# A change to a kernel

A Trainium2 kernel in raw Bass. Each change is traced through the code before it is run; then its result is given, and at the end why.

## The inputs

From the reference program:

~~~python
D_MODEL = 1024
BATCH = 1
SEQ = 512
DEPTH = 1
DEC_BATCH = 8
DEC_SEQ = 1
PAST_LEN = 2048
PAGE_SIZE = 128
N_Q_HEADS = 8
N_KV_HEADS = 2
Q_PER_KV = N_Q_HEADS // N_KV_HEADS
HEAD_DIM = 64
WINDOW = 128
Q_BLOCK = 128
N_BUCKETS = 32
MAX_DISTANCE = 128
N_DELTA_HEADS = 4
DK = 128
DV = 128
CONV_W = 4
CHUNK = 64
N_KEYS = 128
N_EXPERTS = N_KEYS * N_KEYS
PEER_HEADS = 8
PEER_KEY_DIM = 256
PEER_HALF = PEER_KEY_DIM // 2
PEER_TOPK = 16
PEER_BLOCK = 256
RMS_EPS = 1e-6
N_ADA = 6
ATTN_Q_W = N_Q_HEADS * HEAD_DIM
ATTN_KV_W = N_KV_HEADS * HEAD_DIM
DELTA_QK_W = N_DELTA_HEADS * DK
DELTA_V_W = N_DELTA_HEADS * DV
CONV_DIM = 2 * DELTA_QK_W + DELTA_V_W
IN_WIDTHS = (ATTN_Q_W, ATTN_KV_W, ATTN_KV_W, CONV_DIM, N_DELTA_HEADS, N_DELTA_HEADS, DELTA_V_W, D_MODEL, D_MODEL)
IN_W = sum(IN_WIDTHS)
kernel_name = 'hybrid_swa_gdn_peer_step'
~~~

The reference program's inputs, by name, type and shape:

~~~text
x_prompt: float32 [1, 512, 1024]
x_sample: float32 [8, 1, 1024]
cache_swa_k: float32 [1, 8, 128, 2, 64]
cache_swa_v: float32 [1, 8, 128, 2, 64]
state_conv: float32 [1, 8, 3, 1536]
state_delta: float32 [1, 8, 4, 128, 128]
c_prompt: float32 [1, 1024]
c_sample: float32 [8, 1024]
rel_bias: float32 [32, 8]
w_ada: float32 [1, 1024, 6144]
b_ada: float32 [1, 6144]
g_pre_mix: float32 [1, 1024]
g_post_mix: float32 [1, 1024]
g_pre_ffn: float32 [1, 1024]
g_post_ffn: float32 [1, 1024]
w_in: float32 [1, 1024, 4872]
attn_sinks: float32 [1, 8]
w_conv: float32 [1, 4, 1536]
a_log: float32 [1, 4]
dt_bias: float32 [1, 4]
delta_norm: float32 [1, 128]
w_att_out: float32 [1, 512, 1024]
w_delta_out: float32 [1, 512, 1024]
w_out: float32 [1, 1024, 1024]
w_query: float32 [1, 1024, 2048]
sub_keys: float32 [1, 2, 128, 128]
expert_u: float32 [1, 16384, 1024]
expert_v: float32 [1, 16384, 1024]
~~~

## The kernel

This version passes the check below. Parts that the changes do not touch are left out, as marked.

~~~python
from contextlib import ExitStack
from collections import namedtuple
import numpy as np
import concourse.bass as bass
from concourse import mybir
ALU = mybir.AluOpType
ACT = mybir.ActivationFunctionType
AX = mybir.AxisListType
F32 = mybir.dt.float32
U32 = mybir.dt.uint32
P = 128
D = 1024
KT = D // P
SEQ = 512
NT = SEQ // P
NB = 8
TOK = SEQ + NB
CUT = SEQ // 2
PARTS = ((0, CUT), (CUT, TOK))
HQ, HD = 8, 64
HG = 4
DH = 4
# ... lines 23 to 25 left out
PH = 8
# ... lines 27 to 29 left out
NQ = 4
EPS = 1e-6
NEG = -1e30
B_ADA1, B_CONV, B_Q, B_Z, B_GA, B_GB, B_ADA2, B_ATT, B_OD, B_QRY = 16, 12, 4, 4, 8, 8, 32, 4, 4, 16
# ... lines 34 to 38 left out
NCOND = 1 + NB
CHUNK = 4
class Steps:
    def __init__(self, eng, own):
        self.eng, self.own, self.n = eng, own, {}
    def __call__(self, ins, sem=None):
        sem = self.own if sem is None else sem
        ins.then_inc(sem, 1)
        self.n[sem.name] = self.n.get(sem.name, 0) + 1
        self.eng.wait_ge(sem, self.n[sem.name])
class Ring:
    def __init__(self, eng, banks, full, free):
        self.eng, self.banks, self.full, self.free, self.n = eng, banks, full, free, 0
    def to_fill(self):
        if self.n >= len(self.banks):
            self.eng.wait_ge(self.free, self.n - len(self.banks) + 1)
        self.n += 1
        return self.banks[(self.n - 1) % len(self.banks)]
    def to_read(self):
        self.eng.wait_ge(self.full, self.n + 1)
        self.n += 1
        return self.banks[(self.n - 1) % len(self.banks)]
def build(nc, I, O):
    with ExitStack() as ctx:
        def sb(name, shape, dt=F32):
            return ctx.enter_context(nc.sbuf_tensor(name, shape, dt))
        def sem(name):
            return ctx.enter_context(nc.semaphore(name))
# ... lines 67 to 80 left out
        X0, HT0, WB0, CT0, KV0, QT0, Z0, GA0, GB0, R0, E0 = (
            0, 5120, 9280, 13376, 19616, 23712, 25792, 27872, 32032, 36192, 44384)
        def at(lo, *shape):
            v = arena[:, lo:lo + int(np.prod(shape))]
            if len(shape) == 2:
                v = v.rearrange("p (a b) -> p a b", b=shape[1])
            if len(shape) == 3:
                v = v.rearrange("p (a b c) -> p a b c", b=shape[1], c=shape[2])
# ... lines 89 to 95 stand in the diff
        qT = at(QT0, 4, TOK)
        zT = at(Z0, DH, TOK)
        gaT, gbT = at(GA0, KT, TOK), at(GB0, KT, TOK)
        junk = at(GA0, D)
        rnb = at(R0, 2, TOK)
        bias = at(R0, HQ, 256)
        wnat = at(R0 + 2048, KT, NAT_W)
# ... lines 103 to 111 left out
        odT = at(HT0 + 4 * TOK, DH, TOK)
# ... lines 113 to 124 left out
        v_g1, v_s2, v_a2 = (at(E0 + D * i, D) for i in range(3))
        s_g1, s_s2, s_a2 = at(Z0, D)[0:NB], at(GB0, D)[0:NB], at(GB0 + D, D)[0:NB]
        v_g2, s_g2 = at(Z0, D), at(HT0 + 4 * TOK, D)[0:NB]
        h2_all = [at(QT0, D), at(HT0 + 4 * TOK, D), at(HT0 + 4 * TOK + D, D), at(Z0 + D, D), at(GB0 + 8 * (SEQ - P + NB), D)]
# ... lines 129 to 134 left out
        rep = [at(R0 + D * j, D) for j in range(NQ)]
# ... lines 136 to 148 left out
        t2 = at(HIT0, D)
# ... lines 150 to 155 left out
        ssx, rstd, eps, eps128 = sm(0, 8), sm(8, 8), sm(16, 1), sm(17, 1)
# ... lines 157 to 166 left out
        gel = sm(278, 8).rearrange("p (a j) -> p a j", j=NQ)
        svv = sm(318, 32)
        dbank = [ctx.enter_context(nc.psum_tensor(f"dbank{i}", [P, 512], F32)) for i in range(4)]
        abank = [ctx.enter_context(nc.psum_tensor(f"abank{i}", [P, 512], F32)) for i in range(2)]
        fsum = [ctx.enter_context(nc.psum_tensor(f"fsum{i}", [P, 512], F32)) for i in range(2)]
        names = """dring_full dring_free aring_full aring_free w_used consts_in cols_in cT_in x_in wnat_in bias_in
            cst_in keyc_in valc_in sdel_in wfirst_in0 wfirst_in1 wfirst_in2 wlater_in0 wlater_in1 xr0_in xr_in skt_in silu_c ss_ready rms_ready rstd_ready xn_ready hT_ready
# ... lines 174 to 185 stand in the diff
        COL = [t * P for t in range(NT)] + [SEQ]
        def tcols(t):
            return slice(COL[t], COL[t] + ROWS[t])
        UNITS = [(t, h) for t in range(NT - 1) for h in range(PH)] + [(NT, 0)] + [(NT - 1, h) for h in range(PH)]
        TICKS = [(u, t, h, k) for u, (t, h) in enumerate(UNITS) for k in range(8 if t < NT else 4)]
        ORDER = [0, 1, 2, NT, NT - 1]
        LATER = [NT, 1, 2, 3]
# ... lines 193 to 198 left out
                return TICKS[i - behind][1]
            return None
        def unit_of(t, h):
            return UNITS.index((t, h))
# ... lines 203 to 236 stand in the diff
        @block.gpsimd
        def _(pool):
            step = Steps(pool, s.pool_step)
            def row(lo, n):
                return bass.AP(tensor=I["rows"].tensor, offset=lo, ap=[[0, NCOND], [1, n]])
            pool.dma_start(cT[:, :, :], I["cT"]).then_inc(s.cT_in, 16)
            pool.dma_start(x_t[:, 0:NT, :], I["x"].rearrange("(t p) d -> p t d", p=P)).then_inc(s.x_in, 16)
            pool.dma_start(x_t[0:NB, NT, :], I["xs"]).then_inc(s.x_in, 16)
            pool.dma_start(consts[:, :], I["consts"]).then_inc(s.consts_in, 16)
            pool.dma_start(brow1, row(0, 2 * D)).then_inc(s.rows_in, 16)
            pool.dma_start(grow, row(6 * D, 4 * D)).then_inc(s.rows_in, 16)
            pool.dma_start(onehot[:, :], I["onehot"]).then_inc(s.consts_in, 16)
            pool.dma_start(cols[:, :], I["cols"]).then_inc(s.cols_in, 16)
            pool.dma_start(relx[0:32, :], I["rel"]).then_inc(s.cols_in, 16)
            pool.dma_start(cst, I["cst"]).then_inc(s.cst_in, 16)
            pool.wait_ge(s.hT_ready, 1)
            pool.dma_start(brow2, row(2 * D, 4 * D)).then_inc(s.brow_in, 16)
            pool.dma_start(wnat, I["wnat"]).then_inc(s.wnat_in, 16)
            pool.dma_start(skt[:, :, :], I["skt"]).then_inc(s.skt_in, 16)
# ... lines 256 to 259 left out
            for c0, cache, win, last in ((0, "kc", "ks", "kp"), (P, "vc", "vs", "vp")):
                pool.dma_start(O[win][:, 0:WIN - 1, :], I[cache][:, 1:WIN, :]).then_inc(s.out_k, 16)
# ... lines 262 to 267 left out
            pool.dma_start(I["skew"], bext[:, :].unsqueeze(1).to_broadcast([HQ, P, 384])).then_inc(s.ext_out, 16)
# ... lines 269 to 272 left out
            pool.wait_ge(s.mrows_ready, 8)
            pool.dma_start(I["mod"], mrow2).then_inc(s.mod_out, 16)
            pool.wait_ge(s.mod_out, 16)
            pool.dma_start(sdel, I["sdel"]).then_inc(s.sdel_in, 16)
            pool.wait_ge(s.sd_ready, 1)
# ... lines 278 to 302 left out
        def _(act):
            step = Steps(act, s.act_step)
            aring = Ring(act, abank, s.aring_full, s.aring_free)
            A = act.activation
            def empty(dst, cols_from=slice(0, 512), rows=slice(0, P), func=ACT.Copy, **kw):
                b = aring.to_read()
                src = b[rows, cols_from]
                if len(dst.shape) == 3:
                    src = src.rearrange("p (a q) -> p a q", q=dst.shape[2])
                step(A(dst, src, func, **kw), s.aring_free)
# ... lines 313 to 353 left out
            for m in range(2 * DH):
                if m >= 2:
                    act.wait_ge(s.l2_done, m - 1)
                for lo, hi in PARTS:
                    empty(rnb[:, m % 2, lo:hi], slice(0, hi - lo), func=ACT.Sqrt,
                          bias=eps128 if m < DH else eps, scale=float(P) if m < DH else 1.0)
                act.sem_inc(s.rn_ready, 1)
# ... lines 361 to 368 left out
            for blk in range(NT):
# ... lines 370 to 378 left out
                act.sem_inc(s.probT_ready, 1)
# ... lines 380 to 383 left out
            act.sem_inc(s.kTs_ready, 1)
            empty(ex, slice(0, 48), func=ACT.Exp)
            act.sem_inc(s.ex_ready, 1)
# ... lines 387 to 389 left out
            for ch in range(NT):
                if ch == 2:
                    b = aring.to_read()
                    step(A(attT[:, :, SEQ:TOK], b[:, 0:32].rearrange("p (b g) -> p g b", g=HG), ACT.Copy), s.aring_free)
                    act.sem_inc(s.att_done, 1)
# ... lines 395 to 398 left out
                act.sem_inc(s.E_ready, 1)
            act.wait_ge(s.out_small, 64)
            for lv in range(1, 7):
                for ch in range(NT):
                    empty(A2[:, ch, :])
                    act.sem_inc(s.a2_ready, 1)
                if lv == 1:
                    b = aring.to_read()
                    step(A(sdv[0], b[:, 0:32], ACT.Exp))
                    step(A(sdv[1], b[:, 32:64], ACT.Copy), s.aring_free)
                    act.sem_inc(s.sa_ready, 1)
                if lv == 3:
                    empty(sdv[2], slice(0, 32), func=ACT.Sqrt, bias=eps, scale=1.0 / P)
                    act.sem_inc(s.sa_ready, 1)
# ... lines 413 to 434 stand in the diff
                step(A(rstd[r, 7:8], ssx[r, 7:8], ACT.Sqrt, bias=eps[r, :], scale=1.0 / D), s.fr_ready)
            def turned(t):
                if t == NT:
                    empty(h2T[1][:, :, SEQ - P:], slice(0, KT * NB))
                else:
                    for g in range(2):
                        empty(h2T[t > 0][:, 4 * g:4 * g + 4, max(t - 1, 0) * P:max(t, 1) * P])
                act.sem_inc(s.h2T_ready, 1)
            def first_query(m):
                empty(qry0[:, m, :], slice(0, P))
                act.sem_inc(s.qry_ready, 1)
            def query(m):
                b = aring.to_read()
                step(A(qryL[m // PH][:, m % PH, :], b[:, 0:TOK - P], ACT.Copy))
                step(A(qs[:, m % 2, NB * (m // 2):NB * (m // 2) + NB], b[:, SEQ - P:TOK - P], ACT.Copy), s.aring_free)
                act.sem_inc(s.qry_ready, 1)
            def scores(t, g):
                if t:
                    act.wait_ge(s.eg_ready, unit_of(t - 1, 2 * g + 1) + 1)
                empty(sc[:, g * 512:(g + 1) * 512])
                act.sem_inc(s.sc_ready, 1)
            def best_exp(u):
                r = slice(0, P if UNITS[u][0] < NT else PH * NB)
                act.wait_ge(s.best_ready, u + 1)
                A(gexp[r, :], best[r, :], ACT.Exp, bias=nbest[r, :], accum_out=gsum[r, :]).then_inc(s.gexp_ready, 1)
            def select(u):
                if u >= 2:
                    act.wait_ge(s.cur_ready, u - 1)
                    act.wait_ge(s.E4g_ready, u - 1)
# ... lines 464 to 491 stand in the diff
                    for g in range(2):
                        empty(h2sb[:, g * 512:(g + 1) * 512])
                    act.sem_inc(s.h2sb_ready, 1)
# ... lines 495 to 513 stand in the diff
                    best_exp(u + 2)
                if k == 0:
                    act.wait_ge(s.E4g_ready, u + 1)
                for j in (2 * (k % 2), 2 * (k % 2) + 1):
                    q = n // NQ
# ... lines 519 to 526 left out
                    A(S[:, q % 2, j, 0:wide], E4g[:, u % 2, c0:c0 + wide], ACT.Copy, scale=gel[:, q % 2, j:j + 1]).then_inc(s.diag_ready, 1)
# ... lines 528 to 534 left out
                if last_tick(i):
                    r = rows(t)
                    act.wait_ge(s.y_ready, ORDER.index(t))
                    act.wait_ge(ring_used[(n - 1) % SLOTS], (n - 1) // SLOTS + 1)
                    for g in range(2):
                        step(A(t1[r, g * 512:(g + 1) * 512], fsum[g][r, :], ACT.Copy))
# ... lines 541 to 547 stand in the diff
            dring = Ring(pe, dbank, s.dring_full, s.dring_free)
            aring = Ring(pe, abank, s.aring_full, s.aring_free)
            stream = [0]
            def mm(out, lhsT, rhs, first=True, last=True):
                return pe.matmul(out, lhsT, rhs, start=first, stop=last)
            def weights():
                n = USED.index(stream[0])
                pe.wait_ge(w_full[PLACE[n]], 16 * loads(n))
                stream[0] += 1
                return wplace[PLACE[n]].rearrange("p (k m) -> p k m", m=P)
            def block_before_used(ins):
                if stream[0] > 1:
                    ins.then_inc(s.w_used, 1)
# ... lines 561 to 570 left out
            def modulation(blocks):
                for _ in range(blocks):
                    at_, half = divmod(mod_at[0] % (4 * CHUNK), 2)
# ... lines 574 to 583 left out
                    if at_ == KT - 1 and half == 1:
                        last.then_inc(s.dring_full, 1)
# ... lines 586 to 588 left out
            pe.wait_ge(s.mrow_ready, 4)
# ... lines 590 to 592 left out
            last.then_inc(s.dring_full, 1)
            pe.wait_ge(s.xn_ready, NT + 1)
            for k in range(KT):
# ... lines 596 to 598 left out
                last.then_inc(s.dring_full, 1)
# ... lines 600 to 602 left out
            last.then_inc(s.dring_full, 1)
            pe.wait_ge(s.hT_ready, KT + 1)
# ... lines 605 to 741 left out
            for lv in range(1, 7):
# ... lines 743 to 750 left out
                if lv == 1:
                    pe.wait_ge(s.sg_ready, 1)
                    b = aring.to_fill()
                    mm(b[:, 0:64], consts[0:NB, C_ONE:C_ONE + P], sgx[0:NB, :]).then_inc(s.aring_full, 1)
# ... lines 755 to 760 left out
                    last.then_inc(s.dring_full, 1)
                if lv == 2:
                    pe.wait_ge(s.sp_ready, 1)
                    b = dring.to_fill()
                    mm(b[:, 0:32], ones, sdv[5]).then_inc(s.dring_full, 1)
# ... lines 766 to 768 left out
                    last.then_inc(s.dring_full, 1)
                if lv == 3:
                    pe.wait_ge(s.sn_ready, 1)
# ... lines 772 to 774 left out
                    last.then_inc(s.dring_full, 1)
                    pe.wait_ge(s.sn_ready, 2)
                    b = aring.to_fill()
                    mm(b[:, 0:32], ones, sdv[10]).then_inc(s.aring_full, 1)
# ... lines 779 to 784 left out
                for ch in range(NT):
                    pe.wait_ge(s.a2_ready, NT * (lv - 1) + ch + 1)
                    for left, right in ((Tc, A2), (A2, Tc)) if lv < 6 else ((Tc, A2),):
# ... lines 788 to 791 left out
                        last.then_inc(s.dring_full, 1)
            pe.wait_ge(s.wt_ready, NT * 7)
            def outputs(ch):
                pe.wait_ge(s.on_ready, ch + 1)
# ... lines 796 to 801 left out
            def first_deltas():
                pe.wait_ge(s.od_done, 1)
                for m in range(B_OD):
                    pe.wait_ge(w_full[PLACE[N_OD + m]], 16 * loads(N_OD + m))
                    w = wplace[PLACE[N_OD + m]].rearrange("p (k m) -> p k m", m=P)
                    if m % 2 == 0:
                        b = dring.to_fill()
                    for c in range(2):
                        for k in range(4):
# ... lines 811 to 828 stand in the diff
                    w = wfirst[e % 3]
                else:
                    pe.wait_ge((s.wlater_in0, s.wlater_in1)[e % 2], 16 * (e // 2 + 1))
                    w = wlater[e % 2]
                b = aring.to_fill()
                for k in range(KT):
                    last = mm(b[rows(t), 0:256], gaT[:, k, tcols(t)], w[:, k, :], k == 0, k == KT - 1)
                last.then_inc(s.aring_full, 1)
            for ch in range(NT):
                here = slice(ch * P, (ch + 1) * P)
                pe.wait_ge(s.S_ready, ch + 1)
                per_head(dring, s.dring_full, lambda h: ct[:, DH + h, here], delta)
                per_head(aring, s.aring_full, lambda h: ct[:, h, here], delta)
# ... lines 842 to 859 stand in the diff
                if t == NT:
                    b = aring.to_fill()
                    for k in range(KT):
                        last = pe.transpose(b[:, k * NB:(k + 1) * NB], h2_all[NT][0:NB, k * P:(k + 1) * P], consts[0:NB, 0:NB])
# ... lines 864 to 867 left out
            def first_query():
                project(h2T[0], ((0, P),))
            def query():
                project(h2T[1], ((0, TOK - P),))
            def scores(t, g):
                pe.wait_ge(s.qry_ready, 4 * g + 4 + (2 * PH if t else 0))
                b = aring.to_fill()
                for e in range(4):
                    m = 4 * g + e
                    q = qry0[:, m, :] if t == 0 else qryL[m // PH][:, m % PH, (t - 1) * P:t * P]
                    last = mm(b[:, e * P:(e + 1) * P], q, skt[:, m % 2, :])
                last.then_inc(s.aring_full, 1)
            def select(u):
                pe.wait_ge(s.eg_ready, u + 1)
# ... lines 882 to 892 left out
            def replicate(t):
                for j in range(NQ):
                    for g in range(2):
                        b = aring.to_fill()
                        for k in range(4):
                            last = pe.matmul(b[32 * k:32 * k + 32, :], ident[:, 32 * j:32 * j + 32], h2_all[t][:, g * 512:(g + 1) * 512],
                                             start=True, stop=True, skip_group_check=True)
# ... lines 900 to 908 stand in the diff
                    pe.wait_ge(s.merged_ready, KT)
# ... lines 910 to 916 stand in the diff
                    scores(*scores_at(i))
                if t == 1 and h == 5 and k == 2:
                    for g in range(2):
                        b = aring.to_fill()
                        mm(b[:, :], consts[0:NB, C_8P:C_8P + P], h2_all[NT][0:NB, g * 512:(g + 1) * 512]).then_inc(s.aring_full, 1)
                if t == 1 and h == 7 and k == 4:
                    pe.wait_ge(s.qry_ready, 4 * PH)
                    b = aring.to_fill()
# ... lines 925 to 942 stand in the diff
                if first_tick(i) and i:
                    pe.wait_ge(s.f_out, ORDER.index(t))
                n += 2
                for e in range(2):
                    for n_ in range(n - 2, n):
                        j = n_ % NQ
# ... lines 949 to 965 left out
        def _(sp):
            def load(n):
                if PLACE[n] in PLACE[:n]:
                    sp.wait_ge(s.w_used, USED[n - 1 - PLACE[:n][::-1].index(PLACE[n])] + 1)
                fetch(n)
            def fetch(n):
                sp.dma_start(wplace[PLACE[n]], I["wstream"][STREAM[n]]).then_inc(w_full[PLACE[n]], 16)
            def first_quarter(e):
                sp.dma_start(wfirst[e % 3], I["wout"][:, :, e * 256:(e + 1) * 256]).then_inc((s.wfirst_in0, s.wfirst_in1, s.wfirst_in2)[e % 3], 16)
            def later_quarter(e):
                sp.dma_start(wlater[e % 2], I["wout"][:, :, e * 256:(e + 1) * 256]).then_inc((s.wlater_in0, s.wlater_in1)[e % 2], 16)
            for n in range(N_QRY):
                load(n)
            sp.wait_ge(s.wt_ready, NT * 7)
            for e in range(3):
                first_quarter(e)
            sp.wait_ge(s.mg_ready, NT)
            sp.wait_ge(s.E_ready, NT)
            sp.dma_start(x_t[:, 0, :], I["x"][0:P, :]).then_inc(s.xr0_in, 16)
            sp.wait_ge(s.sd_ready, 1)
            for i, v in enumerate((v_g1, v_s2, v_a2)):
# ... lines 987 to 995 stand in the diff
                sp.dma_start(v, I["mod"][1:NCOND, i * D:(i + 1) * D]).then_inc(s.smod_in, 16)
            sp.wait_ge(s.sc_ready, 4)
            later_quarter(1)
            sp.wait_ge(s.out_deltas, 16)
            sp.dma_start(x_t[:, 1:NT, :], I["x"][P:SEQ, :].rearrange("(t p) d -> p t d", p=P)).then_inc(s.xr_in, 16)
            sp.dma_start(x_t[0:NB, NT, :], I["xs"]).then_inc(s.xr_in, 16)
            for e in range(2):
                sp.wait_ge(s.mx_ready, 4 + NT * (e + 1))
                later_quarter(2 + e)
            for e in range(2):
# ... lines 1006 to 1015 stand in the diff
                    sp.dma_start(s_g2, I["mod"][1:NCOND, 3 * D:4 * D]).then_inc(s.sg2_in, 16)
                sp.wait_ge(s.y_ready, n + 1)
                out = O["yp"][t * P:(t + 1) * P, :] if t < NT else O["ys"]
                sp.dma_start(out, x_t[rows(t), t, :]).then_inc(s.out_y, 16)
            sp.wait_ge(s.out_y, 16 * (NT + 1))
        @block.vector
        def _(dve):
            step = Steps(dve, s.dve_step)
            dring = Ring(dve, dbank, s.dring_full, s.dring_free)
            TT, TS, STT, TTR = dve.tensor_tensor, dve.tensor_scalar, dve.scalar_tensor_tensor, dve.tensor_tensor_reduce
            copy, recip = dve.tensor_copy, dve.reciprocal
# ... lines 1027 to 1045 left out
            def modulation(c):
# ... lines 1047 to 1059 left out
                if gain is None:
                    dve.sem_inc(done, 1)
# ... lines 1062 to 1064 left out
            dve.wait_ge(s.rows_in, 32)
# ... lines 1066 to 1069 left out
            for k in range(KT):
                b = dring.to_read()
                step(TS(hT[:, k, 0:SEQ], b[:, :], adaT[:, KT + k, 0:1], adaT[:, k, 0:1], ALU.mult, ALU.add), s.dring_free)
                dve.sem_inc(s.hT_ready, 1)
# ... lines 1074 to 1205 left out
            def sampled(lv):
# ... lines 1207 to 1225 left out
                if lv == 4:
                    dve.wait_ge(s.sa_ready, 2)
# ... lines 1228 to 1247 left out
            for lv in range(7):
# ... lines 1249 to 1252 left out
                for ch in range(NT):
# ... lines 1254 to 1263 left out
                    dve.sem_inc(s.wt_ready, 1)
# ... lines 1265 to 1267 left out
            def gated(ch):
                here = slice(ch * P, (ch + 1) * P)
                b = dring.to_read()
                step(STT(odT[:, :, here], three(b[:, :]), cols[:, K_DN:K_DN + 1], zT[:, :, here], ALU.mult, ALU.mult), s.dring_free)
                dve.sem_inc(s.od_done, 1)
            def first_deltas():
                for m in range(2):
                    b = dring.to_read()
# ... lines 1276 to 1286 stand in the diff
                b = dring.to_read()
                step(TT(three(R), three(b[:, :]), bc(nbeg[:, cs], 2, P), ALU.mult), s.dring_free)
                step(TT(R, R, vb[:, ch, :], ALU.add), s.r_ready)
                if ch:
# ... lines 1291 to 1298 stand in the diff
                b = dring.to_read()
                step(TT(delta[:, :], delta[:, :], b[:, :], ALU.add), s.dring_free)
                dve.sem_inc(s.S_ready, 1)
                b = dring.to_read()
# ... lines 1303 to 1344 stand in the diff
            def did(key, ins):
                ins.then_inc(s.dve_step, 1)
                step.n[s.dve_step.name] += 1
                done_at[key] = step.n[s.dve_step.name]
            def sixteen(chains, part):
                for key, val, idx, src, spare_ in chains:
# ... lines 1351 to 1368 left out
            def search(u, piece):
                t, h = UNITS[u]
                r = slice(0, P if t < NT else PH * NB)
                if piece < 2:
                    if piece == 0:
                        if t < NT:
                            dve.wait_ge(s.sc_ready, 4 * t + h // 2 + 1)
                        else:
                            dve.wait_ge(s.scs_ready, 1)
                        if u:
                            dve.wait_ge(s.eg_ready, u)
# ... lines 1380 to 1387 left out
                if piece == 3:
                    sixteen(whole, 1)
                    TS(nbest[r, :], best[r, 0:1], -1.0, None, ALU.mult).then_inc(s.best_ready, 1)
# ... lines 1391 to 1396 left out
                if piece == 4:
# ... lines 1398 to 1402 left out
                    dve.wait_ge(s.gexp_ready, u + 1)
# ... lines 1404 to 1411 left out
                    TS(pick[r, 1, :], gexp[r, :], gsum[r, 0:1], None, ALU.mult).then_inc(s.eg_ready, 1)
            def gate_pattern(u):
                dve.wait_ge(s.egs_ready, u + 1)
                if u >= 2:
                    dve.wait_ge(s.diag_ready, 2 * [x[0] for x in TICKS].index(u - 1))
# ... lines 1417 to 1423 left out
            def square_sum(t):
                r = rows(t)
                dve.wait_ge(s.f_out, ORDER.index(t) + 1)
                TTR(t2[r, :], t1[r, :], t1[r, :], 1.0, 0.0, ALU.mult, ALU.add, ssx[r, 7:8]).then_inc(s.fs_ready, 1)
                dve.wait_ge(s.fs_ready, ORDER.index(t) + 1)
            def finish(t):
                r = rows(t)
                if t == NT:
                    dve.wait_ge(s.sg2_in, 16)
                else:
                    dve.wait_ge(s.g2_in, 16)
                g2 = v_g2[r, :] if t < NT else s_g2
                dve.wait_ge(s.fr_ready, ORDER.index(t) + 1)
# ... lines 1437 to 1457 stand in the diff
            gate_pattern(0)
            n = 0
            for i, (u, t, h, k) in enumerate(TICKS):
                if t == NT and k == 0:
                    dve.wait_ge(s.h2sb_ready, 1)
                for j in (2 * (k % 2), 2 * (k % 2) + 1):
                    if t < NT and h == 0 and k < 2:
                        dve.wait_ge(s.rep_ready, 8 * t + 2 * j + 2)
                    if n >= 2 * NQ:
                        dve.wait_ge(s.gelu_done, n - 2 * NQ + 1)
                    dve.wait_ge(ring_in[n % SLOTS], 16 * (n // SLOTS + 1))
                    uh = ring[n % SLOTS][:, 0:D]
                    TTR(uh, uh, rep[j] if t < NT else h2sb, 1.0, 0.0, ALU.mult, ALU.add,
                        dot[:, n // NQ % 2, j:j + 1]).then_inc(s.dots_done, 1)
# ... lines 1472 to 1496 left out
        before, behind = counts[i] if i < len(counts) else (0, 0)
# ... lines 1498 to 1540 left out
def kernel(**inputs):
# ... lines 1542 to 1546 left out
    ins = {k: nc.dram_tensor("in_" + k, v.shape, F32, kind="ExternalInput").ap() for k, v in arrays.items()}
    ins["skew"] = nc.dram_tensor("skew", (HQ, P, 384), F32, kind="Internal").ap()
    ins["mod"] = nc.dram_tensor("mod", (NCOND, 4 * D), F32, kind="Internal").ap()
# ... lines 1550 to 1560 left out
~~~

## The check

Each version is built for the chip and then run in the instruction-level simulator with its race detector on. The run must end, and the outputs must be finite and agree with the reference within bounds. A version can fail by a data race, a semaphore race, a deadlock, NaN or inf, wrong values, a read of memory that it has not written, or a refusal by the build. The simulator fills memory that was never written with NaN and refuses most reads of bytes that still belong to an earlier tile.

## Change 1, to the kernel above

~~~diff
--- before.py
+++ after.py
@@ -89,7 +89,7 @@
             return v
         x_t = at(X0, NT + 1, D)
         hT = at(HT0, KT, TOK)
-        wplace = [at(WB0 + D * i, D) for i in range(4)] + [at(E0 + 2408, D)]
+        wplace = [at(WB0 + D * i, D) for i in range(4)] + [at(E0 + 2408, D)] + [at(R0 + D * i, D) for i in range(4)]
         brow1, brow2 = at(GA0 + 2 * D, 2 * D)[0:NCOND], at(GB0, 4 * D)[0:NCOND]
         grow, mrow1, mrow2 = at(KV0, 4 * D)[0:NCOND], at(Z0, 2 * D)[0:NCOND], at(X0, 4 * D)[0:NCOND]
         ct = at(CT0, CT_N, TOK)
@@ -174,12 +174,12 @@
             conv_in conv_out silu_out sq_ready rn_ready l2_done nat_ready rels_ready qT_ready kT_ready ext_ready ext_out
             gx_ready beta_ready g_ready nm_ready exp_done prob_ready probT_ready att_done lt_ready kTs_ready
             ex_ready  mg_ready E_ready L_ready lm_ready a2_ready wt_ready S_ready r_ready vn_ready qs_ready
-            o_ready orms_ready on_ready od_done sg_ready sa_ready sp_ready sn_ready vd_ready sd_ready ods_done merged0_ready merged_ready rows_in brow_in mrow_ready mrows_ready mod_out mod_in smod_in
-            g2_in sg2_in mx_ready ms_ready mr_ready fs_ready fr_ready h2_ready h2T_ready qry_ready  sc_ready scs_ready best_ready gexp_ready eg_ready
+            o_ready orms_ready on_ready od_done sg_ready sa_ready sp_ready sn_ready vd_ready sd_ready ods_done xs_ready merged0_ready merged_ready rows_in brow_in mrow_ready mrows_ready mod_out mod_in smod_in
+            g2_in sg2_in mx_ready mr_ready fs_ready fr_ready h2_ready h2T_ready qry_ready  sc_ready scs_ready best_ready gexp_ready eg_ready
             egs_ready cur_ready E4g_ready rep_ready h2sb_ready dots_done gelu_done diag_ready f_out y_ready
             out_small out_k out_delta out_deltas out_y dve_step act_step pool_step""".split()
         s = namedtuple("Semaphores", names)(*(sem(n) for n in names))
-        w_full = [sem(f"w_full{i}") for i in range(5)]
+        w_full = [sem(f"w_full{i}") for i in range(9)]
         ring_in = [sem(f"ring_in{i}") for i in range(SLOTS)]
         ring_used = [sem(f"ring_used{i}") for i in range(SLOTS)]
         ROWS = [P] * NT + [NB]
@@ -203,34 +203,39 @@
         def rows(t):
             return slice(0, P if t < NT else NB)
         SC_AT = {2: 0, 3: 1, 4: 2, 6: 3}
-        Q_FIRST, MIX_FROM, RES_FROM, Q_FROM = 2, 6, 22, 34
-        SQUARE = {0: (0, 1), 5: (2, 3)}
-        NORMAL = {1: 0, 3: 1, 6: 2, 8: 3}
-        SECOND = {2: 0, 4: 1, 7: 2, 9: 3}
-        TURN = {RES_FROM + 3: 0, RES_FROM + 5: 1, RES_FROM + 8: 2, RES_FROM + 10: 3}
-        def first_queries(i):
-            return range(8 + 2 * (i - Q_FIRST), 10 + 2 * (i - Q_FIRST)) if Q_FIRST <= i < Q_FIRST + 4 else ()
+        OD_FROM, Q_FIRST, MIX_FROM, Q_FROM = 0, 8, 16, 40
+        NORMAL = {30: 0, 31: 1, 33: 2, 35: 3}
+        SECOND = {32: 0, 34: 1, 36: 2, 37: 3}
+        TURN = {34: 0, 36: 1, 38: 2, 39: 3}
+        QUERY = {Q_FROM + (2 * m if m < 4 else 8 + 3 * (m - 4)): m for m in range(2 * PH)}
         def mix_at(i):
             return divmod(i - MIX_FROM, NT) if MIX_FROM <= i < MIX_FROM + 4 * NT else None
-        def query_at(i):
-            return (i - Q_FROM) // 2 if Q_FROM <= i < Q_FROM + 4 * PH and (i - Q_FROM) % 2 == 0 else None
         def scores_at(i):
             u, t, h, k = TICKS[i]
-            if i in (Q_FIRST + 1, Q_FIRST + 3):
-                return 0, 2 + (i - Q_FIRST) // 2
-            if Q_FROM < i <= Q_FROM + 4 * PH and (i - Q_FROM) % 8 == 7:
-                return 1, (i - Q_FROM) // 8
+            if i in (Q_FIRST + 3, Q_FIRST + 7):
+                return 0, 2 + (i - Q_FIRST) // 4
+            if QUERY.get(i - 1, 0) % 4 == 3:
+                return 1, QUERY[i - 1] // 4
             if 1 <= t < NT - 1 and k == 4 and h in SC_AT:
                 return t + 1, SC_AT[h]
             return None
+        MEANS = []
+        for i in range(64):
+            if mix_at(i) and mix_at(i)[0] == 3:
+                MEANS.append(("n", mix_at(i)[1]))
+            if i in NORMAL:
+                MEANS.append(("x", NORMAL[i]))
+        def mean_at(kind, n):
+            return 3 + MEANS.index((kind, n))
         N_BR = B_ADA1 + B_CONV + B_Q + B_Z + B_GA + B_GB + B_ADA2
         N_OD = N_BR + B_ATT
         N_QRY = N_OD + B_OD
         N_AGAIN = N_QRY + B_QRY
         N_AHEAD = N_BR - 4
-        PLACE = ([n % 5 if n < N_AHEAD else n % 4 for n in range(N_QRY)] + [0, 1] * 4 + [2, 0, 1, 3] * 2 + [0, 1, 2, 3] * 4)
+        PLACE = ([n % 5 if n < N_AHEAD else n % 4 for n in range(N_QRY)] + [5, 6, 7, 8] * 2 + [0, 1, 2, 3] * 6)
         STREAM = list(range(N_AGAIN)) + list(range(N_QRY, N_AGAIN))
-        USED = list(range(N_OD + 2)) + [N_QRY + 6, N_QRY + 7] + [N_OD + 2 + m for m in range(8)] + list(range(N_QRY + 8, N_AGAIN + B_QRY))
+        USED = (list(range(N_OD)) + [N_QRY + 5 + m for m in range(B_OD)] + [N_OD + 1 + m for m in range(8)]
+                + list(range(N_QRY + 9, N_AGAIN + B_QRY + 1)))
         def loads(n):
             return PLACE[:n + 1].count(PLACE[n])
         block = ctx.enter_context(nc.Block())
@@ -413,22 +418,27 @@
             def mixed(t, e):
                 empty(h2_all[t][rows(t), e * 256:(e + 1) * 256], slice(0, 256), rows(t))
                 act.sem_inc(s.mx_ready, 1)
+            def means(t, src, junk_):
+                r = rows(t)
+                step(A(junk_[r, :], src[r, :], ACT.Square, accum_out=ssx[r, t:t + 1]))
+                step(A(rstd[r, t:t + 1], ssx[r, t:t + 1], ACT.Sqrt, bias=eps[r, :], scale=1.0 / D), s.mr_ready)
             for ch in range(NT):
                 empty(E1[:, 1, :])
                 act.sem_inc(s.qs_ready, 1)
-                if ch == NT - 1:
-                    for e in range(4):
-                        mixed(0, e)
                 empty(E2[:, 0, :])
                 act.sem_inc(s.vn_ready, 1)
+                if ch == 2:
+                    mixed(0, 0)
+                    mixed(0, 1)
+                if ch == 3:
+                    act.wait_ge(s.xs_ready, 1)
+                    means(0, x_t[:, 0, :], t2)
                 act.wait_ge(s.o_ready, ch + 1)
                 step(A(rms4, rms4, ACT.Sqrt, bias=eps, scale=1.0 / P), s.orms_ready)
-            roots = [0]
-            def root(t):
-                r = rows(t)
-                roots[0] += 1
-                act.wait_ge(s.ms_ready, roots[0])
-                step(A(rstd[r, t:t + 1], ssx[r, t:t + 1], ACT.Sqrt, bias=eps[r, :], scale=1.0 / D), s.mr_ready)
+                if ch == 2:
+                    mixed(0, 2)
+                    mixed(0, 3)
+                    means(0, h2_all[0], t2)
             def root_f(t):
                 r = rows(t)
                 act.wait_ge(s.fs_ready, ORDER.index(t) + 1)
@@ -464,28 +474,28 @@
                 wide = 32 if UNITS[u][0] < NT else 16
                 empty(egs[:, u % 2, 0:wide], slice(0, wide))
                 act.sem_inc(s.egs_ready, 1)
-            def replicate():
-                for j in range(NQ):
-                    for g in range(2):
-                        empty(rep[j][:, g * 512:(g + 1) * 512])
-                        act.sem_inc(s.rep_ready, 1)
+            def replicate(j):
+                for g in range(2):
+                    empty(rep[j][:, g * 512:(g + 1) * 512])
+                    act.sem_inc(s.rep_ready, 1)
             def woven(i):
                 if i < 0 or i >= len(TICKS):
                     return
                 u, t, h, k = TICKS[i]
-                for m in first_queries(i):
-                    first_query(m)
+                if Q_FIRST <= i < Q_FIRST + PH:
+                    first_query(i)
                 if mix_at(i):
                     e, n = mix_at(i)
                     mixed(LATER[n], e)
-                for at_ in (SQUARE.get(i - RES_FROM), NORMAL.get(i - RES_FROM)):
-                    if at_ is not None:
-                        for n in at_ if isinstance(at_, tuple) else (at_,):
-                            root(LATER[n])
+                    if e == 3:
+                        means(LATER[n], h2_all[LATER[n]], at(GB0 + 2 * D, D))
+                if i in NORMAL:
+                    act.wait_ge(s.xs_ready, NORMAL[i] + 2)
+                    means(LATER[NORMAL[i]], x_t[:, LATER[NORMAL[i]], :], at(GB0 + 2 * D, D) if NORMAL[i] < 2 else at(GA0, D))
                 if i in TURN:
                     turned(LATER[TURN[i]])
-                if query_at(i) is not None:
-                    query(query_at(i))
+                if i in QUERY:
+                    query(QUERY[i])
                 if scores_at(i):
                     scores(*scores_at(i))
                 if t == 1 and h == 5 and k == 2:
@@ -495,19 +505,21 @@
                 if t == 1 and h == 7 and k == 4:
                     empty(scs[0:PH * NB, :, :], slice(0, 2 * NKEY), slice(0, PH * NB))
                     act.sem_inc(s.scs_ready, 1)
-            root(0)
-            root(0)
             act.wait_ge(s.out_deltas, 16)
             turned(0)
             for m in range(8):
+                if m == 4:
+                    scores(0, 0)
+                if m == 6:
+                    best_exp(0)
                 first_query(m)
-                if m % 4 == 3:
-                    scores(0, m // 4)
             act.wait_ge(s.out_delta, 16)
-            best_exp(0)
             select(0)
-            best_exp(1)
-            replicate()
+            scores(0, 1)
+            for j in range(NQ):
+                if j == 2:
+                    best_exp(1)
+                replicate(j)
             n = 0
             for i, (u, t, h, k) in enumerate(TICKS):
                 if u + 2 < len(UNITS) and k == (4 if t < NT else 3):
@@ -541,7 +553,8 @@
                     act.sem_inc(s.f_out, 1)
                     if t < NT - 1:
                         woven(i)
-                        replicate()
+                        for j in range(NQ):
+                            replicate(j)
             root_f(NT - 1)
         @block.tensor
         def _(pe):
@@ -811,18 +824,20 @@
                             c0 = P * (2 * (m % 2) + c)
                             last = mm(b[:, c0:c0 + P], w[:, 4 * c + k, :], odT[:, k, 0:P], k == 0, k == 3)
                             if m + c + k == 0:
-                                last.then_inc(s.w_used, 1)
+                                block_before_used(last)
                     if m % 2:
                         last.then_inc(s.dring_full, 1)
-            def other_deltas(first):
-                w = weights()
-                for c in range(2):
-                    b = dring.to_fill()
-                    for k in range(4):
-                        last = mm(b[:, 0:TOK - P], w[:, 4 * c + k, :], odT[:, k, P:TOK], k == 0, k == 3)
-                        if not first and c == 0 and k == 0:
-                            block_before_used(last)
-                    last.then_inc(s.dring_full, 1)
+                stream[0] += 1
+            held = [None]
+            def other_deltas(c):
+                if c % 2 == 0:
+                    held[0] = weights()
+                b = dring.to_fill()
+                for k in range(4):
+                    last = mm(b[:, 0:TOK - P], held[0][:, 4 * (c % 2) + k, :], odT[:, k, P:TOK], k == 0, k == 3)
+                    if c % 2 == 0 and k == 0:
+                        block_before_used(last)
+                last.then_inc(s.dring_full, 1)
             def mix(t, e):
                 if t == 0:
                     pe.wait_ge((s.wfirst_in0, s.wfirst_in1, s.wfirst_in2)[e % 3], 16 * (e // 3 + 1))
@@ -842,18 +857,21 @@
                 if ch:
                     outputs(ch - 1)
                 pe.wait_ge(s.r_ready, ch + 1)
-                if ch == NT - 1:
-                    pe.wait_ge(s.merged0_ready, 1)
-                    for e in range(4):
-                        mix(0, e)
                 per_head(aring, s.aring_full, lambda h: Wc[:, ch, h * P:(h + 1) * P], E1[:, 0, :])
                 if ch == 0:
                     sample_state(3)
+                if ch == 1:
+                    first_deltas()
                 if ch == 2:
-                    first_deltas()
+                    pe.wait_ge(s.merged0_ready, 1)
+                    mix(0, 0)
+                    mix(0, 1)
                 pe.wait_ge(s.vn_ready, ch + 1)
                 per_head(dring, s.dring_full, lambda h: kdec[:, ch, h * P:(h + 1) * P], E2[:, 0, :])
                 per_head(dring, s.dring_full, lambda h: ATc[:, ch, h * P:(h + 1) * P], E2[:, 0, :])
+                if ch == 2:
+                    mix(0, 2)
+                    mix(0, 3)
             outputs(NT - 1)
             def turned(t):
                 pe.wait_ge(s.h2_ready, [0, *LATER].index(t) + 1)
@@ -900,9 +918,12 @@
                         last.then_inc(s.aring_full, 1)
             def woven(i):
                 u, t, h, k = TICKS[i]
-                if i < 2:
-                    other_deltas(False)
-                for m in first_queries(i):
+                if OD_FROM <= i < OD_FROM + KT:
+                    if i == OD_FROM:
+                        pe.wait_ge(s.od_done, NT)
+                        pe.wait_ge(s.ods_done, 1)
+                    other_deltas(i - OD_FROM)
+                if Q_FIRST <= i < Q_FIRST + PH:
                     first_query()
                 if mix_at(i):
                     e, n = mix_at(i)
@@ -910,7 +931,7 @@
                     mix(LATER[n], e)
                 if i in TURN:
                     turned(LATER[TURN[i]])
-                if query_at(i) is not None:
+                if i in QUERY:
                     pe.wait_ge(s.h2T_ready, NT + 1)
                     query()
                 if scores_at(i):
@@ -925,18 +946,15 @@
                     for e in range(2):
                         last = mm(b[0:PH * NB, e * P:(e + 1) * P], qs[:, e, :], skt[:, e, :])
                     last.then_inc(s.aring_full, 1)
-            pe.wait_ge(s.od_done, NT)
-            pe.wait_ge(s.ods_done, 1)
-            other_deltas(True)
-            other_deltas(False)
             turned(0)
             pe.wait_ge(s.h2T_ready, 1)
             pe.wait_ge(s.skt_in, 16)
             for m in range(8):
+                if m == 4:
+                    scores(0, 0)
                 first_query()
-                if m % 4 == 3:
-                    scores(0, m // 4)
             select(0)
+            scores(0, 1)
             replicate(0)
             n = 0
             for i, (u, t, h, k) in enumerate(TICKS):
@@ -987,9 +1005,10 @@
                 sp.dma_start(v, bass.AP(tensor=I["mod"].tensor, offset=i * D, ap=[[0, P], [1, D]])).then_inc(s.mod_in, 16)
             sp.wait_ge(s.mx_ready, 1)
             first_quarter(3)
+            sp.wait_ge(s.mx_ready, 4)
             for n in range(N_QRY, N_AGAIN):
                 load(n)
-            sp.wait_ge(s.w_used, USED[N_AGAIN - 2] + 1)
+            sp.wait_ge(s.w_used, USED[N_AGAIN - 3] + 1)
             later_quarter(0)
             sp.wait_ge(s.merged_ready, KT)
             for i, v in enumerate((s_g1, s_s2, s_a2)):
@@ -1006,10 +1025,10 @@
                 sp.wait_ge(s.mx_ready, 4 + NT * (e + 3))
                 for m in range(2):
                     fetch(N_AGAIN + 2 * e + m)
+            sp.wait_ge(s.h2_ready, 2)
+            sp.dma_start(v_g2, bass.AP(tensor=I["mod"].tensor, offset=3 * D, ap=[[0, P], [1, D]])).then_inc(s.g2_in, 16)
             for n in range(N_AGAIN + 4, N_AGAIN + B_QRY):
                 load(n)
-            sp.wait_ge(s.h2_ready, 2)
-            sp.dma_start(v_g2, bass.AP(tensor=I["mod"].tensor, offset=3 * D, ap=[[0, P], [1, D]])).then_inc(s.g2_in, 16)
             for n, t in enumerate(ORDER):
                 if n == 1:
                     sp.wait_ge(s.rep_ready, 16)
@@ -1276,11 +1295,27 @@
                     v, a = gbT[:, 4 * m:4 * m + 4, 0:P], gaT[:, 4 * m:4 * m + 4, 0:P]
                     step(TT(v, v, three(b[:, :]), ALU.mult), s.dring_free)
                     step(TT(a, a, v, ALU.add), s.dve_step if m == 0 else s.merged0_ready)
-            def other_deltas(m):
-                for c in (2 * m, 2 * m + 1):
-                    b = dring.to_read()
-                    step(TT(gbT[:, c, P:TOK], gbT[:, c, P:TOK], b[:, 0:TOK - P], ALU.mult), s.dring_free)
-                    step(TT(gaT[:, c, P:TOK], gaT[:, c, P:TOK], gbT[:, c, P:TOK], ALU.add), s.merged_ready)
+            def other_deltas(c):
+                b = dring.to_read()
+                step(TT(gbT[:, c, P:TOK], gbT[:, c, P:TOK], b[:, 0:TOK - P], ALU.mult), s.dring_free)
+                step(TT(gaT[:, c, P:TOK], gaT[:, c, P:TOK], gbT[:, c, P:TOK], ALU.add), s.merged_ready)
+            def inverse(t, k):
+                r = rows(t)
+                dve.wait_ge(s.mr_ready, k)
+                step(recip(rstd[r, t:t + 1], rstd[r, t:t + 1]))
+            def normal_part(t, k):
+                r = rows(t)
+                h, g1 = h2_all[t][r, :], v_g1[r, :] if t < NT else s_g1
+                inverse(t, k)
+                step(STT(h, h, rstd[r, t:t + 1], g1, ALU.mult, ALU.mult))
+                step(TT(x_t[r, t, :], x_t[r, t, :], h, ALU.add), s.xs_ready)
+            def second_part(t, k):
+                r = rows(t)
+                h = h2_all[t][r, :]
+                a2, s2 = (v_a2[r, :], v_s2[r, :]) if t < NT else (s_a2, s_s2)
+                inverse(t, k)
+                step(STT(h, x_t[r, t, :], rstd[r, t:t + 1], a2, ALU.mult, ALU.mult))
+                step(TT(h, h, s2, ALU.add), s.h2_ready)
             step(dve.memset(delta[:, :], 0.0), s.S_ready)
             for ch in range(NT):
                 cs = slice(4 * ch, 4 * ch + 4)
@@ -1291,8 +1326,12 @@
                     gated(ch - 1)
                 if ch == 0:
                     state_sum(3)
-                if ch == 2:
+                if ch == 1:
                     first_deltas()
+                if ch == 3:
+                    dve.wait_ge(s.mod_in, 48)
+                    dve.wait_ge(s.xr0_in, 16)
+                    normal_part(0, 1)
                 dve.wait_ge(s.qs_ready, ch + 1)
                 step(TT(three(o), three(qs), bc(ex[:, cs], 2, P), ALU.mult))
                 step(TT(three(delta[:, :]), three(delta[:, :]), bc(ex[:, 32 + 4 * ch:36 + 4 * ch], 2, P), ALU.mult))
@@ -1303,42 +1342,12 @@
                 step(TT(o, o, b[:, :], ALU.add), s.dring_free)
                 step(TT(R, o, o, ALU.mult))
                 step(dve.tensor_reduce(rms4, three(R), AX.X, ALU.add), s.o_ready)
+                if ch == 3:
+                    second_part(0, 2)
                 dve.wait_ge(s.orms_ready, ch + 1)
                 step(recip(rms4, rms4))
                 step(TT(three(o), three(o), bc(rms4, 2, P), ALU.mult), s.on_ready)
             gated(NT - 1)
-            roots = [0]
-            def square(src, t):
-                r = rows(t)
-                step(TTR(t2[r, :], src, src, 1.0, 0.0, ALU.mult, ALU.add, ssx[r, t:t + 1]), s.ms_ready)
-                roots[0] += 1
-                return roots[0]
-            def inverse(t, k):
-                r = rows(t)
-                dve.wait_ge(s.mr_ready, k)
-                step(recip(rstd[r, t:t + 1], rstd[r, t:t + 1]))
-            def square_part(t):
-                return square(h2_all[t][rows(t), :], t)
-            def normal_part(t, k):
-                r = rows(t)
-                h, g1 = h2_all[t][r, :], v_g1[r, :] if t < NT else s_g1
-                inverse(t, k)
-                step(STT(h, h, rstd[r, t:t + 1], g1, ALU.mult, ALU.mult))
-                step(TT(x_t[r, t, :], x_t[r, t, :], h, ALU.add))
-                return square(x_t[r, t, :], t)
-            def second_part(t, k):
-                r = rows(t)
-                h = h2_all[t][r, :]
-                a2, s2 = (v_a2[r, :], v_s2[r, :]) if t < NT else (s_a2, s_s2)
-                inverse(t, k)
-                step(STT(h, x_t[r, t, :], rstd[r, t:t + 1], a2, ALU.mult, ALU.mult))
-                step(TT(h, h, s2, ALU.add), s.h2_ready)
-            dve.wait_ge(s.mod_in, 48)
-            dve.wait_ge(s.xr0_in, 16)
-            dve.wait_ge(s.mx_ready, 4)
-            second_part(0, normal_part(0, square_part(0)))
-            for m in range(2):
-                other_deltas(m)
             done_at = {}
             def after(*keys):
                 dve.wait_ge(s.dve_step, max(done_at[k] for k in keys))
@@ -1437,21 +1446,16 @@
                 step(recip(rstd[r, 7:8], rstd[r, 7:8]))
                 step(STT(t1[r, :], t1[r, :], rstd[r, 7:8], g2, ALU.mult, ALU.mult))
                 TT(x_t[r, t, :], x_t[r, t, :], t1[r, :], ALU.add).then_inc(s.y_ready, 1)
-            kept = {}
             def woven(i):
-                if i < 2:
-                    other_deltas(2 + i)
-                n = i - RES_FROM
-                for at_ in SQUARE.get(n, ()):
-                    if n == 0 and at_ == 0:
+                if OD_FROM <= i < OD_FROM + KT:
+                    other_deltas(i - OD_FROM)
+                if i in NORMAL:
+                    if NORMAL[i] == 0:
                         dve.wait_ge(s.xr_in, 32)
                         dve.wait_ge(s.smod_in, 48)
-                    dve.wait_ge(s.mx_ready, 4 + 3 * NT + at_ + 1)
-                    kept[at_] = square_part(LATER[at_])
-                if n in NORMAL:
-                    kept[NORMAL[n]] = normal_part(LATER[NORMAL[n]], kept[NORMAL[n]])
-                if n in SECOND:
-                    second_part(LATER[SECOND[n]], kept[SECOND[n]])
+                    normal_part(LATER[NORMAL[i]], mean_at("n", NORMAL[i]))
+                if i in SECOND:
+                    second_part(LATER[SECOND[i]], mean_at("x", SECOND[i]))
             for u in range(2):
                 for piece in range(5):
                     search(u, piece)
~~~

### Trace

1. The hunks in order.
   - `wplace` gains four slots at `R0 + D*i`, the columns of `rep`.
   - `ms_ready` becomes `xs_ready`; `w_full` grows from 5 to 9.
   - The tick tables, `MEANS`, `PLACE` and `USED` are rewritten.
   - ACT: `means` replaces `root`; `mixed(0, e)` moves to chunk 2; junk goes to `t2`, `GB0+2D` or `GA0`. The order before the ticks changes, and `replicate(j)` is split.
   - PE: `first_deltas` moves to chunk 1, counts as a stream position and calls `block_before_used`. `other_deltas(c)` runs at ticks 0..7. `mix(0, e)` moves to chunk 2.
   - SP: a wait `mx_ready` 4 before the query loads, index `N_AGAIN - 3`, and `v_g2` loaded earlier.
   - DVE: `normal_part(0)` and `second_part(0)` move into chunk 3, and the squares leave DVE.

2. Stream numbers. N_BR = 16+12+4+4+8+8+32 = 84, N_OD = 88, N_QRY = 92, N_AGAIN = 108. `PLACE` has 92 + 8 + 24 = 124 entries. `USED` has 88 + 4 + 8 + len(range(101, 125)) = 124. On PE, positions 0..87 come first and `first_deltas` takes 88 through `stream[0] += 1`. `first_query` 0..7 takes 89..96, `other_deltas` at c = 0, 2, 4, 6 takes 97..100, `first_query` 8..15 takes 101..108, and the later queries take 109..124. `USED` gives 97..100 for blocks 88..91, 89..96 for 92..99 and 101..124 for the rest. Every position finds its block, and no `weights()` call asks for 88.

3. Does `w_used` still count? Position p raises it to p. In `first_deltas`, `stream[0]` is 88 > 1, so it increments to 88 before the stream advances. The hidden `project` must increment once per block; its body is not printed, but position 89 then gives 89. The old `first` exemption is gone because `first_deltas` now owns a position. The counts agree.

4. SP loads. Blocks 92..95 go to slots 5..8 with no earlier tenant in `PLACE`. Block 96 waits for 90, fired by `first_query(1)` on block 93, which is already loaded. Block 99 waits for 93, fired on block 96. Block 100 (slot 0) waits for USED[88]+1 = 98, fired by `other_deltas(2)` at tick 2; block 103 waits for 101, fired by `first_query(8)` on block 100. Block 107 waits for USED[103]+1 = 105, fired on block 104. No cycle.

5. `later_quarter(0)`: the old last-four order was slots 2, 0, 1, 3, with index 106 in slot 1. Now the order is 0, 1, 2, 3 and slot 1 holds 105, so `N_AGAIN - 3` keeps the same condition, `w_used` ≥ 107. `later_quarter(1)` waits for `sc_ready` 4, which ACT gives at tick 15 after PE used block 107. `fetch` into slots 0, 1 follows `mx_ready` 16 and into slots 2, 3 follows 20, after quarters 2 and 3 are read.

6. Can slots 5..8 collide with `rep`? ACT writes `rep[0]` after `first_query(7)`, whose bank PE fills after reading block 99. The Trainium skill states that matmuls complete in program order, so PE has finished all four slots. Could the DMA hit live data at R0 in chunk 3? The new `sp.wait_ge(s.mx_ready, 4)` puts all four `mix(0, e)` behind. The addresses of `wfirst`, `Wc`, `ATc`, `kdec` and `E1` are left out, so this rests open.

7. Aring order in chunk 2. PE fills the query product, the `Wc` product, mixes 0 and 1, then after `vn_ready` mixes 2 and 3. ACT reads E1, E2, `mixed(0,0)`, `mixed(0,1)`, waits `o_ready`, then reads mixes 2 and 3. Orders agree. Mixes 2 and 3 fill the two banks freed by mixes 0 and 1. Quarter 3 waits for `mx_ready` 1, given by mix 0 in the same chunk. SP reaches it after `sd_ready`, whose increment is hidden; nothing printed ties it to chunk 3.

8. `first_deltas` at chunk 1: PE needs `od_done` 1 from `gated(0)`, and DVE runs `gated(ch - 1)` at ch = 1 just before `first_deltas()`. PE has issued `outputs(0)`. On dring both sides place it after the outputs and before the `kdec` product. Blocks 88..91 need at most `w_used` 88, which its own first matmul gives.

9. Chunk 3 handshake: ACT finishes `means(0, h2_all[0])` at the end of chunk 2, mr_ready 1. DVE `normal_part(0, 1)` waits for it, then raises `xs_ready` to 1 before `qs_ready`. ACT waits for 1 after E2, gives mr_ready 2, then waits for `o_ready` 4. DVE posts `o_ready` before `second_part(0, 2)`. No cycle. `rstd` alternates ACT, DVE, ACT behind these waits.

10. Later means. `mixed` at e = 3 falls on ticks 28..31. `MEANS` is n0, n1, n2, x0, n3, x1, x2, x3, numbered 3..10, and ACT emits mix before `NORMAL` in a tick, so the order matches. DVE tick 30 waits 3, 31 waits 4, 32 waits 6, 33 waits 5, 34 waits 8, 35 waits 7, 36 waits 9, 37 waits 10. Each needed ACT tick is 28, 29, 30, 30, 31, 31, 33, 35, at least two earlier except 36 and 37, which still have 3 and 2. ACT waits `xs_ready` 2, 3, 4, 5, raised at DVE ticks 30, 31, 33, 35. That closes provided `woven` sits after the dots; its call lines are left out.

11. Junk overlaps. `GB0+2D` spans offsets 2048..3071; `s_s2` and `s_a2` end at 2048 and `h2_all[4]` begins at 8·392 = 3136. The gbT products are finished through `merged_ready` and PE's mix wait. `h2T[1]` is 8·392 wide at a hidden address; if it is GB0, turning starts at tick 34, and the later two means use GA0, where gaT's last reader is the mix of tick 31. For t = 0, `t2` at HIT0 is now written in chunks 2 and 3, earlier than before. HIT0 is not printed, so its neighbours cannot be checked.

12. odT lives until tick 7; `h2_all[1]` and `h2_all[2]` cover it, and are first written from tick 16 behind `merged_ready` KT = 8. `h2_all[0]` at QT0 is written one chunk earlier; the reader of queries (attention) ended before the chunk loop. `s_g1` is read at tick 30, while `v_g2` overwrites Z0 after `h2_ready` 2 from tick 32.

13. Turns and queries: PE needs `h2_ready` 2, 3, 4, 5, given at DVE ticks 32, 34, 36, 37, for turns at 34, 36, 38, 39. Query ticks are 40, 42, 44, 46, then 48, 51 up to 81; scores fall at 47, 58, 70, 82. The next tile's first scores come at unit 10, k = 4, tick 84, so `sc_ready` order holds. For tile 0, tick 11 has `qry_ready` 12 and tick 15 has 16.

14. Start order: PE and ACT both place `scores(0,0)` before `first_query(4)`, then select, `scores(0,1)`, replicate. `best_exp(0)` needs only `sc_ready` 1 through DVE's search, and `best_exp(1)` needs `eg_ready` 1 and `sc_ready` 1. Both are met without PE's later work.

15. Every traceable count and handoff closes. The riskiest new accesses are the query blocks over R0, ordered against the mixes by `sp.wait_ge(s.mx_ready, 4)`, and ACT's early write of `t2`, whose address is unseen. Were a fault present, a data race there would be the likely form. The printed lines point to a pass.

Verdict before the run: it passes the check (chance of passing: 75 in 100).

### Result

The version passed the check. It also gave the right result on a Trainium2 chip.

## Why change 1 passed

A near version deadlocked:

~~~text
DeadlockException: Deadlock detected!
simulate(): machine quiescent with 22 timeline(s) still parked — deadlock:
  Core 0: PE waits for ACT, ACT waits for DVE, DVE waits for SP, SP waits for PE.
  Core 0: PE is stuck at I-10014 (Matmult, kernel.py:971): diag_ready (Sem204) is 132 and must be >= 133. ACT I-4163 (Activation, kernel.py:539) would add 1, but comes 2 instructions after I-4160, where ACT is stuck; 387 more instructions would add to it.
[cut]
~~~

From that version to this one:

~~~diff
--- before.py
+++ after.py
@@ -1026,8 +1026,8 @@
                 for m in range(2):
                     fetch(N_AGAIN + 2 * e + m)
+            sp.wait_ge(s.h2_ready, 2)
+            sp.dma_start(v_g2, bass.AP(tensor=I["mod"].tensor, offset=3 * D, ap=[[0, P], [1, D]])).then_inc(s.g2_in, 16)
             for n in range(N_AGAIN + 4, N_AGAIN + B_QRY):
                 load(n)
-            sp.wait_ge(s.h2_ready, 2)
-            sp.dma_start(v_g2, bass.AP(tensor=I["mod"].tensor, offset=3 * D, ap=[[0, P], [1, D]])).then_inc(s.g2_in, 16)
             for n, t in enumerate(ORDER):
                 if n == 1:
~~~

The easiest place to break was SP's queue order. `finish(0)` on DVE waits for `g2_in`, whose DMA SP issues. Tile 0 ends at tick 63. Queries now fall at ticks 40, 42, 44, 46, then 48, 51, up to 81. The last block, 123, waits for `w_used` ≥ `USED[119] + 1` = 121, which query 12 fires at tick 72.

The near version put `load(n)` for blocks 112..123 before the `v_g2` DMA. PE had to reach tick 72 before SP could send what DVE needs to leave tile 0. The message gives PE → ACT → DVE → SP → PE, with `diag_ready` at 132 and 133 wanted. At two per tick that is tick 66, short of 72. The DVE wait is likely `g2_in` and the SP wait likely `w_used`; the message names neither.

Here `sp.wait_ge(s.h2_ready, 2)` and the DMA come first. `h2_ready` reaches 2 at DVE tick 32, after `s_g1` at the same Z0 was read at tick 30. Block 112 is first needed at tick 48, so it can follow.

Before change 1 the late DMA was safe: queries ran every second tick from 34, block 123 needed `w_used` 120, and query 12 fired that at tick 58, before 63. The rule comes from the code: SP stays at an unmet wait and issues nothing behind it. The message confirms the cycle.

The trace in hindsight. The forecast was right. No step decided the real risk: step 12 ordered `v_g2` after `h2_ready` 2 only for the overlap with `s_g1`, and step 4 stopped at block 107, so `g2_in` against the loads of 112..123 was never traced.

Step 15, "Every traceable count and handoff closes", claims more than was traced: they do close in this version, but `g2_in` was left out, and so was block 123's wait for 121, which is met only at tick 72.

Step 12, "first written from tick 16", is false for `h2_all[1]` and `h2_all[2]`: `LATER[0]` is NT, so they are first written at ticks 17 and 18.

Step 10, "at least two earlier except 36 and 37", names an exception that is none: ticks 36 and 37 have leads of 3 and 2, so all eight are at least two earlier.

Steps 3, 6, 7, 10, 11 and 12 leaned on left-out lines. The pass settles for the checker the doubts about R0, `t2` at HIT0 and `h2T[1]`; the chip run gave the right result.

To carry over. When work that fires a queue's waits is spread over later ticks, recompute the tick that releases each wait, and check that every DMA queued behind it on the same issuing engine is not needed earlier, as `v_g2` was by tile 0's `finish`.
